# A change to a kernel

A Trainium2 kernel in Tile. Each change is traced through the code before it is run; then its result is given, and at the end why.

## The inputs

From the reference program:

~~~python
D_MODEL = 1024
BATCH = 1
SEQ = 512
DEPTH = 1
DEC_BATCH = 8
DEC_SEQ = 1
PAST_LEN = 1024
PAGE_SIZE = 128
HEAD_DIM = 64
R_HEADS = 8
R_WIDTH = R_HEADS * HEAD_DIM
DECAY_LORA = 64
ICLR_LORA = 64
GATE_LORA = 128
R_COLS = 3 * R_WIDTH + DECAY_LORA + ICLR_LORA + GATE_LORA
LNX_EPS = 64e-5
CONV_CH = 512
CONV_K = 31
SWA_GROUPS = ((128, 1), (512, 4), (2048, 16))
N_GROUPS = len(SWA_GROUPS)
G_HEADS = 4
A_WIDTH = N_GROUPS * G_HEADS * HEAD_DIM
Q_BLOCK = 128
ATTN_SCALE = HEAD_DIM ** -0.5
N_BRANCH = 3
D_FF = 2816
FFN_K = 3
OFF_R = 0
OFF_C = OFF_R + R_COLS
OFF_Q = OFF_C + 2 * CONV_CH
OFF_K = OFF_Q + A_WIDTH
OFF_V = OFF_K + A_WIDTH
OFF_GATE = OFF_V + A_WIDTH
IN_COLS = OFF_GATE + N_BRANCH * D_MODEL
ALPHA = (2 * DEPTH) ** 0.25
BETA = (8 * DEPTH) ** -0.25
LN_EPS = 1e-5
kernel_name = 'hybrid_rwkv7_conformer_dilated_swa_step'
~~~

The reference program's inputs, by name, type and shape:

~~~text
x_prompt: float32 [1, 512, 1024]
x_sample: float32 [8, 1, 1024]
state_shift: float32 [1, 8, 1, 1792]
state_wkv: float32 [1, 8, 8, 64, 64]
state_conv: float32 [1, 8, 30, 512]
cache_swa_a: float32 [1, 8, 128, 2, 4, 64]
cache_swa_b: float32 [1, 8, 512, 2, 4, 64]
cache_swa_c: float32 [1, 8, 1024, 2, 4, 64]
state_ffn: float32 [1, 8, 2, 5632]
w_in: float32 [1, 1024, 8192]
rwkv_mu: float32 [1, 1792]
rwkv_w0: float32 [1, 512]
rwkv_w_up: float32 [1, 64, 512]
rwkv_a0: float32 [1, 512]
rwkv_a_up: float32 [1, 64, 512]
rwkv_g_up: float32 [1, 128, 512]
rwkv_k_k: float32 [1, 512]
rwkv_k_a: float32 [1, 512]
rwkv_r_k: float32 [1, 8, 64]
rwkv_ln_g: float32 [1, 512]
rwkv_ln_b: float32 [1, 512]
w_rwkv_out: float32 [1, 512, 1024]
conv_dw: float32 [1, 31, 512]
conv_dw_b: float32 [1, 512]
conv_ln_g: float32 [1, 512]
conv_ln_b: float32 [1, 512]
w_conv_out: float32 [1, 512, 1024]
w_attn_out: float32 [1, 256, 1024]
gate_b: float32 [1, 3, 1024]
w_o: float32 [1, 1024, 1024]
ln1_g: float32 [1, 1024]
ln1_b: float32 [1, 1024]
w_ffn_in: float32 [1, 1024, 5632]
ffn_dw: float32 [1, 3, 5632]
ffn_dw_b: float32 [1, 5632]
w_ffn_out: float32 [1, 2816, 1024]
ln2_g: float32 [1, 1024]
ln2_b: float32 [1, 1024]
~~~

## The kernel

This version passes the check below. Parts that the changes do not touch are left out, as marked.

~~~python
import math
from collections import deque
from contextlib import ExitStack
import numpy as np
import concourse.bass as bass
import concourse.tile as tile
from concourse import mybir
F32 = mybir.dt.float32
F32R = mybir.dt.float32r
AF = mybir.ActivationFunctionType
ALU = mybir.AluOpType
AX = mybir.AxisListType
NT = 520
HB = 260
ALPHA = 2.0 ** 0.25
EXPC = math.exp(-0.5)
LN_EPS = 1e-5
GN_EPS = 64e-5
SCALE = 0.125
NEG = -1.0e30
R_ORDER = [12, 13, 4, 5, 6, 7, 0, 1, 2, 3, 8, 9, 10, 11]
G_ORDER = [1, 2, 0]
B_ORDER = [1, 2, 0]
N_EARLY = 0
N_R = 0
Z_ORDER = (R_ORDER[:N_R] + [c for j in range(4) for c in (18 + j, 14 + j)] + R_ORDER[N_R:]
# ... lines 27 to 31 left out
_PP = [('mu', 14), ('w0', 4), ('a0', 4), ('k_k', 4), ('k_a', 4), ('r_k', 4), ('gng', 4), ('gnb', 4),
# ... lines 33 to 38 left out
NPP = _o
# ... lines 40 to 43 left out
    def add(name, a):
        full = np.zeros((128, a.shape[1]), np.float32)
        full[:a.shape[0]] = a
        out.append((name, full))
# ... lines 48 to 62 left out
    row = (p % 32) // 2
# ... lines 64 to 77 left out
    def place(lst):
        off, o = {}, 0
        for n, a in lst:
            off[n] = (o, a.shape[1])
            o += a.shape[1]
        return off, np.concatenate([a for _, a in lst], 1).astype(np.float32)
    return place(plain) + place(out)
COFF, CST, ROFF, CSR = make_consts()
NCST, NCSR = CST.shape[1], CSR.shape[1]
IN_SHAPES = {
    'xT': (128, 8, NT), 'wz': (64, 128, 1024), 'wo': (8, 128, 1024), 'wfi': (44, 128, 1024),
    'wfo': (8, 128, 2816), 'wat': (8, 128, 256), 'wcv': (8, 128, 512), 'wrw': (8, 128, 512), 'lora': (3, 128, 512),
    'pp': (128, NPP), 'cst': (128, NCST), 'csr': (128, NCSR), 'sshift': (128, 14, 8), 'sconv': (128, 4, 8, 30),
# ... lines 91 to 93 left out
OUT_SHAPES = {
# ... lines 95 to 100 left out
def build(tc, nc, I, O):
    V, S, T, G = nc.vector, nc.scalar, nc.tensor, nc.gpsimd
    st = ExitStack()
    HP = 1000000
    NZ, NF, NL, NA = 18, 24, 10, 5
    PD, PA, PG = 3, 2, 3
    LOW = 100000
    AHEAD = (0, 5, 6)
    YG = 7
    GT2 = ()
    LQ = nc.gpsimd
    YK, YI, YL, YA = 20, 50, 8, 4
    def hp(more=0):
        return tc.high_priority(HP + more)
    cp = st.enter_context(tc.tile_pool(name="cp", bufs=1))
    wp = st.enter_context(tc.tile_pool(name="wp", bufs=2))
    pool = st.enter_context(tc.tile_pool(name="pool", bufs=NF))
    ph = ExitStack()
    sp = ph.enter_context(tc.tile_pool(name="sp", bufs=2))
    pd = st.enter_context(tc.tile_pool(name="pd", bufs=PD, space=bass.MemoryType.PSUM))
    pf = st.enter_context(tc.tile_pool(name="pf", bufs=3, space=bass.MemoryType.PSUM))
    dr = st.enter_context(tc.tile_pool(name="dr", bufs=2, space=bass.MemoryType.DRAM))
    def t2(name, shape=(128, NT), dt=F32):
        return pool.tile(list(shape), dt, tag="t2", name=name)
    def z2(name, shape=(128, NT), dt=F32):
        return pool.tile(list(shape), dt, tag="z", bufs=NZ, name=name)
    def l2(name, shape=(128, NT), dt=F32):
        return pool.tile(list(shape), dt, tag="l2", bufs=NL, name=name)
    def a2(name, shape=(128, NT), dt=F32):
        return pool.tile(list(shape), dt, tag="a2", bufs=NA, name=name)
    def fg(name):
        return pf.tile([128, 512], F32, tag="fg", bufs=PG, name=name)
    def fl(name):
        return pf.tile([128, 512], F32, tag="fl", bufs=PA, name=name)
    def act(out, in_, func=AF.Copy, **kw):
        return S.activation(out, in_, func, **kw)
    def tt(out, a, b, op):
        return V.tensor_tensor(out, a, b, op=op)
    def stt(out, a, s, b, op0=ALU.mult, op1=ALU.add):
        return V.scalar_tensor_tensor(out, a, s, b, op0=op0, op1=op1)
    def ts(out, a, s1, s2, op0=ALU.mult, op1=ALU.add):
        return V.tensor_scalar(out, a, s1, s2, op0=op0, op1=op1)
    otz, xiz = t2, t2
    H1, J1, H2, J2 = (1,), range(2,8), (0,1), (7,)
    W = ''
# ... lines 146 to 153 left out
    HS = (slice(0, HB), slice(HB, NT))
    def hact(out, ps, *a, **kw):
        for h in range(2):
            act(out[:, HS[h]], ps[h], *a, **kw)
    def htt(out, ps, b):
        for h in range(2):
            tt(out[:, HS[h]], ps[h], b[:, HS[h]], ALU.mult)
    def hstt(x, a, ps):
        for h in range(2):
            stt(x[:, HS[h]], x[:, HS[h]], a, ps[h])
    x_hi = cp.tile([128, 8, NT], F32R, tag="xh", name="x_hi")
    x_lo = cp.tile([128, 8, NT], F32R, tag="xl", name="x_lo")
    pp = cp.tile([128, NPP], F32, name="pp")
    cst = cp.tile([128, NCST], F32, name="cst")
    csr = cp.tile([128, NCSR], F32R, name="csr")
    def cache_pieces():
        for nm, rows, skip, cut in (('a', 127, 1, 127), ('b', 511, 1, 73), ('c', 1024, 0, 64)):
            for b in range(8):
                for r in range(0, rows, cut):
                    yield (O['o_c' + nm][b:b + 1, r * 512:(r + cut) * 512],
                           I['c' + nm][b:b + 1, (skip + r) * 512:(skip + r + cut) * 512])
    pieces = cache_pieces()
    def cache_step(n=1):
        for _ in range(n):
            pc = next(pieces, None)
            if pc is not None:
                nc.sync.dma_start(*pc)
    nload = [0]
    def split(hi, lo, src):
        act(hi, src)
        return tt(lo, src, hi.bitcast(F32), ALU.subtract)
    def split1(alloc, name, src):
        hi = alloc(f"{name}h", dt=F32R)
        lo = alloc(f"{name}l", dt=F32R)
        split(hi, lo, src)
        return hi, lo
    def parts(key, alloc, name, src):
        return (src,) if key in W else split1(alloc, name, src)
    def wload(src, n):
        raw = wp.tile([128, 8, 128], F32, tag="raw", bufs=2, name="raw")
        with tc.issue_after(x_load.ins):
            ins = nc.sync.dma_start(raw[:, :n].rearrange("p k m -> p (k m)"), src)
        nload[0] += 1
        if nload[0] > 1 and late:
            with tc.issue_after(ins.ins):
                late.popleft()()
        elif nload[0] > 6:
            with tc.issue_after(ins.ins):
                cache_step(2 if nload[0] % 3 == 0 else 1)
        return raw
    def wsplit(raw, n, where=None):
        if where is None:
            where = [[wp.tile([128, 8, 128], F32R, tag=t, name=t) for t in ("whi", "wlo")]]
        ks, k0 = [], 0
        for hi, lo in where:
            m = min(hi.shape[1], n - k0)
            if m > 0:
                split(hi[:, :m], lo[:, :m], raw[:, k0:k0 + m])
                ks += [(hi[:, k], lo[:, k]) for k in range(m)]
            k0 += m
        return ks
    def wunit(src, n, where=None):
        with hp():
            return wsplit(wload(src, n), n, where)
    def wz(*allocs):
        return [[alloc("wz", (128, 4, 128), F32R) for _ in range(2)] for alloc in allocs]
    late = deque()
    w0 = []
    with hp():
        whi0, wlo0 = [wp.tile([128, 8, 128], F32R, tag=t, name=t) for t in ("whi", "wlo")]
        raw0 = wp.tile([128, 8, 128], F32, tag="raw", bufs=2, name="raw")
        nload[0] += 1
        for k in range(8):
            xr = t2(f"xr{k}")
            x_load = nc.sync.dma_start(xr, I['xT'][:, k, :])
            if k < 2:
                q = slice(4 * k, 4 * k + 4)
                nc.sync.dma_start(raw0[:, q].rearrange("p k m -> p (k m)"), I['wz'][0][:, k * 512:k * 512 + 512])
                split(whi0[:, q], wlo0[:, q], raw0[:, q])
            split(x_hi[:, k, :], x_lo[:, k, :], xr)
            w0.append((whi0[:, k], wlo0[:, k]))
    def P(name, i=0, n=1):
        o = PPO[name] + i
        return pp[:, o:o + n]
    def C(name, rows=128):
        o, n = COFF[name]
        return cst[:rows, o:o + n]
    def R(name, rows=128):
        o, n = ROFF[name]
        return csr[:rows, o:o + n]
    ident = C('ident')
    XS = [(x_hi[:, k, :], x_lo[:, k, :]) for k in range(8)]
    sshift = sp.tile([128, 14, 8], F32, name="sshift", bufs=1)
    omu = sp.tile([128, 14], F32, name="omu", bufs=1)
    gbh = sp.tile([128, 24], F32, name="gbh", bufs=1)
    oma = sp.tile([128, 4], F32, name="oma", bufs=1)
    def load_pp():
        nc.sync.dma_start(pp, I['pp'])
        ts(omu, P('mu', 0, 14), -1.0, 1.0)
        V.tensor_scalar(gbh, P('gb', 0, 24), 0.5, None, op0=ALU.mult)
        ts(oma, P('k_a', 0, 4), -1.0, 1.0)
    def load_csr(o, n):
        raw = t2(f"csr{o}")[:, :n]
        nc.sync.dma_start(raw, I['csr'][:, o:o + n])
        act(csr[:, o:o + n], raw)
    lor = []
    def lora_load(l):
        raw = t2(f"lr{l}", (128, 4, 128))
        nc.sync.dma_start(raw.rearrange("p k m -> p (k m)"), I['lora'][l])
        lor.append(parts("l", lambda n, dt: t2(n, (128, 4, 128), dt), f"lw{l}", raw))
    def load_first():
        load_pp()
        nc.sync.dma_start(sshift, I['sshift'])
        if N_R:
            for l in range(3):
                lora_load(l)
    with tc.issue_after(x_load.ins):
        load_first()
    late.extend(lambda o=o: load_csr(o, NCSR // 2) for o in range(0, NCSR, NCSR // 2))
    if not N_R:
        late.extend(lambda l=l: lora_load(l) for l in range(3))
    late.append(lambda: nc.sync.dma_start(cst, I['cst']))
    epsb = cp.tile([128, 2], F32, name="epsb")
    V.memset(epsb[:, 0:1], LN_EPS)
    V.memset(epsb[:, 1:2], GN_EPS)
    last_mm, last_one, nmm, stages = [None], [None], [0], deque()
    def mm3(ps, w, X, first, last, halves):
        for i, h in enumerate(halves):
            for k, ((hi, lo), (xh, xl)) in enumerate(zip(w, X)):
                for q, (a, x) in enumerate(((hi, xh), (hi, xl), (lo, xh))):
                    with ExitStack() as es:
                        if last_mm[0] is not None:
                            es.enter_context(tc.issue_after(last_mm[0].ins))
                        nmm[0] += 1
                        if stages and nmm[0] >= NS:
                            es.enter_context(tc.issue_after(stages.popleft().ins))
                            nmm[0] = 0
                        last_mm[0] = T.matmul(ps[i], lhsT=a, rhs=x[:, HS[h]], start=first and k == 0 and q == 0,
                                              stop=last and k == len(w) - 1 and q == 2)
    def dps(n=2):
        return [pd.tile([128, 512], F32, tag="d", name="ps")[:, :HB] for h in range(n)]
    def densemm(ps, w, X, first=True, last=True, halves=(0, 1)):
        with tc.high_priority(-LOW):
            mm3(ps, w, X, first, last, halves)
    def dense(w, X):
        ps = dps()
        densemm(ps, w, X)
        return ps
    zi = [0]
    def zchunk():
        i = zi[0]
        zi[0] += 1
        w = w0 if i == 0 else wunit(I['wz'][i], 8)
        return dense(w, XS)
    def mmh(name, lhsT, X, psl=None, start=True, stop=True, rows=128):
        r = []
        if len(X) == 1:
            lhsT = lhsT.bitcast(F32)
        for h in range(2):
            p_ = fg(f"{name}{h}") if psl is None else psl[h]
            for i, x in enumerate(X):
                T.matmul(p_[:rows, :HB], lhsT=lhsT, rhs=x[:, HS[h]], start=start and i == 0,
                         stop=stop and i == len(X) - 1)
            r.append(p_)
        return r
    CY = []
    ZM, CU, qkv, mg, ks = {}, [], {}, [], []
    XR, XC, XA, XM = [], [], [], []
    OT = []
    inv = []
    last_m = [None]
    shp = sp.tile([128, 14, 9], F32, name="shp", bufs=1)
    smp = sp.tile([128, 6, 4, 8], F32, name="smp", bufs=1)
    pct = sp.tile([128, 4, 8], F32, name="pct", bufs=1)
    def rchunk(c):
        psv = zchunk()
        ze = z2(f"ze{c}")
        zm = z2(f"zm{c}")
        with hp():
            hact(ze, psv)
            hact(zm, psv, AF.Identity, scale=omu[:, c:c + 1])
        stt(zm[:, 1:512], ze[:, 0:511], P('mu', c), zm[:, 1:512])
        stt(zm[:, 512:520], sshift[:, c, :], P('mu', c), zm[:, 512:520])
        G.tensor_copy(shp[:, c, :], ze[:, 511:520])
        return zm
    def lora(l, p, X, out, *a, **kw):
        for h in range(2):
            ps = fg("lor")[:, :HB]
            wx = ((0, 0), (0, 1), (1, 0))[:2 * len(X) - 1]
            for i, (w, x) in enumerate(wx):
                T.matmul(ps, lhsT=lor[l][w][:, p, :], rhs=X[x][:, HS[h]], start=i == 0, stop=i == len(wx) - 1)
            act(out[:, HS[h]], ps, *a, **kw)
    gs, bdv = [], []
    gt2 = l2
    sqkv = sp.tile([128, 18, 8], F32, name="sqkv", bufs=1)
    stat = [sp.tile([128, 2, 4, 2, 4], F32, name=f"stat{f}", bufs=1) for f in range(2)]
    OF = [[], []]
    def tok(x, i, fam):
        return x[:, i * 128:(i + 1) * 128] if fam == 0 else x[:, i:512:4]
    def res(x, i):
        return x[:, i * 130:i * 130 + 128]
    def hact_res(out, ps):
        for h in range(2):
            act(out.rearrange("p (i n) -> p i n", i=4)[:, :, h * 65:h * 65 + 65],
                ps[h].rearrange("p (n i) -> p i n", i=4))
    def queue(mms):
        prev = None
        for mm in mms:
            with ExitStack() as es:
                if prev is not None:
                    es.enter_context(tc.issue_after(prev.ins))
                prev = mm()
        return prev
    def scores(fam, i):
        ps = [fl("s").rearrange("p (a b) -> p a b", a=2) for a in range(2)]
        lo = 128 if (fam == 0 and i == 0) else 0
        def mm(a, pr, g):
            o = a * 64
            if fam == 0:
                return lambda: T.matmul(ps[a][:, pr, lo:256], lhsT=qkv[0][0][pr][o:o + 64, i * 128:(i + 1) * 128],
                                        rhs=qkv[0][1][pr][o:o + 64, (i - 1) * 128 + lo:(i + 1) * 128],
                                        start=True, stop=True)
            return lambda: T.matmul(ps[a][:, pr, g * 128:(g + 1) * 128], lhsT=res(qkv[1 + g][0][pr], i)[o:o + 64],
                                    rhs=res(qkv[1 + g][1][pr], i)[o:o + 64], start=True, stop=True)
        with hp(), ExitStack() as es:
            if last_po[0] is not None:
                es.enter_context(tc.issue_after(last_po[0].ins))
            queue(mm(a, pr, g) for pr in range(2) for g in ((1, 0) if fam else (0,)) for a in (1, 0))
        mk = C('maskB' if fam else 'maskA')
        out = [a2("sc", (128, 2, 256)) for a in range(2)]
        for pr in range(2):
            for a in range(2):
                s, hd = out[a], 2 * pr + a
                V.tensor_tensor_reduce(s[:, pr, lo:], ps[a][:, pr, lo:], mk[:, lo:], -SCALE, 3.0e38, ALU.add, ALU.min,
                                       stat[fam][:, fam, i, 0, hd:hd + 1])
                act(s[:, pr, lo:], s[:, pr, lo:], AF.Exp, scale=-1.0, bias=stat[fam][:, fam, i, 0, hd:hd + 1],
                    accum_out=stat[fam][:, fam, i, 1, hd:hd + 1])
        return out
    last_po = [None]
    def values(fam, i, s, VT):
        kbs = (1,) if (fam == 0 and i == 0) else (0, 1)
        PTs = []
        for pr in range(2):
            pt = fl("pt").rearrange("p (a b c) -> p a b c", a=2, b=2)
            PT = a2("PT", (128, 2, 2, 128))
# ... lines 399 to 401 left out
            if pr:
                V.tensor_copy(PT[:, :, kbs[0]:], pt[:, :, kbs[0]:])
            else:
                act(PT[:, :, kbs[0]:], pt[:, :, kbs[0]:])
            PTs.append(PT)
        po = fg("po")
        with hp():
            last_po[0] = queue((lambda pr=pr, a=a, kb=kb: T.matmul(
                po[a * 64:a * 64 + 64, pr * 128:pr * 128 + 128], lhsT=VT(kb, 2 * pr + a), rhs=PTs[pr][:, a, kb, :],
                start=kb == kbs[0], stop=kb == 1)) for pr in ((1, 0) if fam else (0, 1)) for kb in kbs for a in range(2))
        for pr in range(2):
            act(tok(OF[fam][pr], i, fam), po[:, pr * 128:pr * 128 + 128])
    def exchange(fam, t):
        a = [stat[0][:, fam, t].rearrange("p q h -> p (q h)"),
             stat[1][32 * t:32 * t + 32, fam].rearrange("p i q h -> p i (q h)")]
        G.dma_start(a[1 - fam], a[fam])
    def family(fam, VT):
        for i in range(4):
            s = scores(fam, i)
            yield YA
            values(fam, i, s, VT(i))
            if fam == 0:
                exchange(0, i)
            yield YA
    def spread(q):
        ex = sp.tile([128, 2, 32, 2], F32, tag="ex", name="ex")
        src = smp[:, q].rearrange("p a b -> p (a b)")
        tt(ex, src[:, None, :, None].to_broadcast([128, 2, 32, 2]),
           C('pm')[:, None, None, :].to_broadcast([128, 2, 32, 2]), ALU.mult)
        ps = fl("spr")
        T.matmul(ps[:, :64], lhsT=ex.rearrange("p a b c -> p (a b c)"), rhs=C('E'), start=True, stop=True)
        return ps
    def stream_rwkv():
# ... lines 435 to 452 left out
        for p in range(4):
            g = t2(f"g{p}")
            lora(2, p, gx, g)
            gd = dr.tile([128, NT], F32, tag=f"gd{p}", bufs=1, name=f"gd{p}")
# ... lines 457 to 459 left out
        for p in range(4):
# ... lines 461 to 465 left out
            ex = act(P1[p][:, :, 1:65], cs[p][:, 0:512].rearrange("p (s j) -> p s j", j=64), AF.Exp, scale=-EXPC)
            with tc.issue_after(ex.ins):
                act(smp[:, 1, p, :], cs[p][:, 512:520], AF.Exp, scale=-EXPC)
            act(cs[p][:, 0:512], cs[p][:, 0:512], AF.Exp, scale=EXPC)
# ... lines 470 to 480 left out
        for p in range(4):
            mmh("n8", R('hz')[:, 96 - 32 * p:194 - 32 * p], sqs[p], psl=n8, start=p == 0, stop=p == 3, rows=98)
        rn = t2("rn", (98, NT))
        for h in range(2):
            act(rn[:, HS[h]], n8[h][:98, :HB], AF.Sqrt)
            V.tensor_scalar(rn[:, HS[h]], rn[:, HS[h]], 1e-12, None, op0=ALU.max)
            V.reciprocal(rn[:, HS[h]], rn[:, HS[h]])
        rn = parts("i", lambda n, dt: t2(n, (98, NT), dt), "rn", rn)
        yield 8
        def seg(x, sb):
            return x[:, sb * 256:sb * 256 + 256].rearrange("p (s j) -> p s j", j=64)
        dX = [[dr.tile([128, 4, 512], F32, tag=f"d{i}{sb}", bufs=1, name=f"d{i}{sb}") for i in range(4)]
              for sb in range(2)]
        vd = dr.tile([128, 4, NT], F32, tag="vd", bufs=1, name="vd")
        scr = dr.tile([2, 2, 2, 16, 1024], F32, tag="scr", bufs=1, name="scr")
        scx = dr.tile([2, 2, 16, 64, 64], F32, tag="scx", bufs=1, name="scx")
        sct = dr.tile([2, 2, 16, 1024], F32, tag="sct", bufs=1, name="sct")
# ... lines 498 to 504 left out
        NB = {}
        for p in range(4):
# ... lines 507 to 509 left out
            for h in range(2):
                stt(kk[:, HS[h]], k[:, HS[h]], P('k_k', p), rb[h][:, :HB], ALU.mult, ALU.mult)
            k1 = t2(f"k1{p}")
            ts(k1, a, P('k_a', p), oma[:, p:p + 1])
# ... lines 514 to 518 left out
            for sb in range(2):
                bk = t2(f"bk{p}{sb}", (128, 4, 2, 64))
                kr = t2(f"kr{p}{sb}", (128, 4, 2, 64))
                cc = slice(sb * 4, sb * 4 + 4)
                pin = seg(cs[p], sb)
                for o in (0, 64):
                    h = slice(o, o + 64)
                    tt(bk[h, :, 1 - o // 64, :], seg(b, sb)[h], pin[h], ALU.mult)
                    tt(bk[h, :, o // 64, :], seg(k1, sb)[h], pin[h], ALU.mult)
# ... lines 528 to 564 left out
            for h in range(2):
                ps = fg("bs")
                q = p * 32
                for i, x in enumerate(rk):
                    T.matmul(ps[:98, :HB], lhsT=R('hz')[:, 96 - q:194 - q].bitcast(x.dtype), rhs=x[:, HS[h]],
                             start=i == 0, stop=i == len(rk) - 1)
                act(bsv[q:q + 2, HS[h]], ps[q:q + 2, :HB])
            yield YK
        bd = dr.tile([128, NT], F32, tag="bd", bufs=1, name="bd")
        G.dma_start(bd, bsv)
        bdv.extend((bd, vd))
        nd = sp.tile([128, 32, 32], F32, tag="nd", bufs=1, name="nd")
        G.dma_start(nd.rearrange("p i j -> p (i j)"), scr.rearrange("a b s c e -> (a b s c) e"))
        xd = sp.tile([128, 32, 32], F32, tag="xd", bufs=1, name="xd")
# ... lines 579 to 601 left out
        XI = {}
        for sb in range(2):
            T1 = t2("T1", (128, 16, 32))
            X = [xiz(f"X{sb}{i}", (128, 4, 2, 64)) for i in range(2)]
# ... lines 606 to 640 left out
        L = {}
        heads = [(p, par) for p in range(4) for par in range(2)]
        def stage(k, n, ins):
            if n >= C0 and k in SG:
                stages.append(ins)
        def reload(n):
            sb, c = n // 4, n % 4
            L[n] = [t2(f"rl{i}", (128, 4, 128)) for i in range(4)]
            for x, d in zip(L[n], dX[sb]):
                LQ.dma_start(x, d[:, :, c * 128:(c + 1) * 128])
            vc = sp.tile([128, 4, 64], F32, tag="vc", name="vc")
            LQ.dma_start(vc, vd[:, :, n * 64:n * 64 + 64])
            L[n].append(vc)
        for sb in range(2):
            for c in range(4):
                first = sb == 0 and c == 0
                n = sb * 4 + c
                A_ = lambda par, p: L[n][par][:, p]
                B_ = lambda p: L[n][2][:, p]
                K_ = lambda p, i: L[n][3][:, p, i * 64:i * 64 + 64]
                X_ = lambda p: XI[sb][p // 2][:, c, p % 2, :]
# ... lines 662 to 677 left out
                for p, par in heads:
                    o, r = par * 64, 64 - par * 64
                    ins = T.matmul(psq[r:r + 64, p * 64:(p + 1) * 64], lhsT=A_(par, p)[o:o + 64, 0:64],
                                   rhs=sv_[o:o + 64, p, par, :], start=p == 0, stop=first and p == 3)
                pso = fg("o")
                if not first:
                    for p, par in heads:
                        o, r = par * 64, 64 - par * 64
# ... lines 686 to 692 left out
                qs = sp.tile([128, 256], F32, tag="qs", name="qs")
# ... lines 694 to 710 left out
                for p, par in heads:
                    o = par * 64
                    ins = T.matmul(pso[o:o + 64, p * 64:p * 64 + 64], lhsT=sv_[:, p, par, :],
                                   rhs=A_(par, p)[:, 64:128], start=first and p == 0, stop=p == 3)
                stage('o', n, ins)
                Sn = sp.tile([128, 4, 64], F32, tag="S", name="S")
                pstv = pst[:, :256].rearrange("p (a b) -> p a b", a=4)
                pcb = pct[:, :, sb * 4 + c, None].to_broadcast([128, 4, 64])
                if first:
                    tt(Sn, pstv, pcb, ALU.mult)
                else:
                    tt(Sn, pstv, Sst, ALU.add)
                    tt(Sn, Sn, pcb, ALU.mult)
# ... lines 724 to 730 left out
    def stream_gn():
# ... lines 732 to 736 left out
        for h in range(2):
            sl = slice(h * 256, 256 + h * 264)
            n = 256 + h * 8
            if h:
                yield ('w', 'o1')
                yield ('w', 'samp')
            def hl(key, name, src, rows=128):
                if key in W:
                    return (src,)
                x = [gt2(f"{name}{i}", (rows, n), F32R) for i in range(2)]
                split(x[0], x[1], src)
                return x
            def mmx(ps, lhsT, x, start=True, stop=True):
                for i, v in enumerate(x):
                    T.matmul(ps, lhsT=lhsT.bitcast(v.dtype), rhs=v, start=start and i == 0,
                             stop=stop and i == len(x) - 1)
            v8 = fl("v8")
            for p in range(4):
# ... lines 755 to 783 left out
    def stream_rsamp():
        yield ('w', 'b1')
        sv = sp.tile([128, 6, 64], F32, name="sv", bufs=1)
        for q in range(5):
            act(sv[:, q, :], spread(q)[:, :64])
        ps = spread(5)
        for vh in range(2):
            act(sv[vh * 64:vh * 64 + 64, 5, 0:32], ps[vh * 64:vh * 64 + 64, vh * 32:vh * 32 + 32])
        so = sp.tile([128, 32], F32, name="so", bufs=1)
        for q in range(4):
# ... lines 794 to 797 left out
            def kb(i):
                return sv[:, i:i + 1, :].to_broadcast([128, 8, 64])
            sa = sp.tile([128, 8], F32, tag="sa", name="sa")
# ... lines 801 to 811 left out
        ps = fl("sot")
# ... lines 813 to 821 left out
    def stream_conv():
        accs = []
        cps = sp.tile([128, 4, 8], F32, name="cps", bufs=1)
# ... lines 825 to 850 left out
        for j in range(4):
            for h in range(2):
                sl = slice(h * HB, (h + 1) * HB)
                stt(accs[j][:, sl], pm[h][:, :HB], -1.0 / 512, accs[j][:, sl])
        pv = [fl(f"cv{h}") for h in range(2)]
        for j in range(4):
            sq = l2(f"csq{j}")
            act(sq, accs[j], AF.Square)
            if j:
                tt(cq, cq, sq, ALU.add)
            else:
                cq = sq
        mmh("cv", R('ones'), parts("b", l2, "cq", cq), psl=pv)
        rs = l2("crs")
        for h in range(2):
            sl = slice(h * HB, (h + 1) * HB)
            act(rs[:, sl], pv[h][:, :HB], AF.Sqrt, bias=epsb[:, 0:1], scale=1.0 / 512)
        V.reciprocal(rs, rs)
        yield 6
# ... lines 870 to 875 left out
    def stream_attn():
# ... lines 877 to 880 left out
        VB = {}
        def vb(i):
            if i not in VB:
                ps = fl("vt")
                for g in range(2):
                    for p in range(2):
                        T.transpose(ps[:, g * 256 + p * 128:g * 256 + p * 128 + 128],
                                    res(qkv[1 + g][2][p], i), ident)
                VB[i] = a2(f"vb{i}", (128, 2, 256))
                act(VB[i], ps.rearrange("p (a b) -> p a b", a=2))
            return lambda kb, hd: VB[i][:, kb, hd * 64:hd * 64 + 64]
# ... lines 892 to 896 left out
        VA = []
# ... lines 898 to 908 left out
        for f in range(2):
            m, l = stat[f][:, :, :, 0], stat[f][:, :, :, 1]
            mx = sp.tile([128, 4, 4], F32, tag="mx", name="mx")
            e = sp.tile([128, 2, 4, 4], F32, tag="me", name="me")
# ... lines 913 to 932 left out
    def stream_asamp():
        yield ('w', 'q0')
        srq = sp.tile([128, 3, 64], F32, name="srq", bufs=1)
        srk = sp.tile([128, 6, 64], F32, name="srk", bufs=1)
        for q in range(9):
            ex = sp.tile([128, 4, 16, 2], F32, tag="ex", name="ex")
# ... lines 939 to 942 left out
            T.matmul(ps[:, :64], lhsT=ex.rearrange("p a b c -> p (a b c)"), rhs=C('E'), start=True, stop=True)
            act(srq[:, q, :] if q < 3 else srk[:, q - 3, :], ps[:, :64])
        scr_ = sp.tile([128, 83], F32, name="scr_", bufs=1)
        for i in range(10):
            yield 2
            kx = l2("kx", (128, 8, 64))
            G.dma_start(kx.rearrange("p a b -> p (a b)"), I['kx'][i])
            g = 0 if i < 4 else (1 if i < 8 else 2)
            tt(kx, kx, srq[:, g:g + 1, :].to_broadcast([128, 8, 64]), ALU.mult)
            V.tensor_reduce(scr_[:, i * 8:i * 8 + 8], kx, axis=AX.X, op=ALU.add)
        tmp3 = sp.tile([128, 3, 64], F32, name="tmp3", bufs=1)
# ... lines 954 to 956 left out
        sml = sp.tile([128, 4], F32, name="sml", bufs=1)
        V.tensor_reduce(sml[:, 0:1], scr_, axis=AX.X, op=ALU.max)
        ps = fl("smx")
        T.transpose(ps[0:1, :128], sml[:, 0:1], ident)
        mxr = sp.tile([1, 2, 128], F32, name="mxr", bufs=1)
# ... lines 962 to 964 left out
        ps = fl("smb")
# ... lines 966 to 968 left out
        ps = fl("sml")
        T.matmul(ps[:, 0:1], lhsT=C('selsum'), rhs=sml[:, 2:3], start=True, stop=True)
        V.reciprocal(sml[:, 3:4], ps[:, 0:1])
        osum = sp.tile([128, 64], F32, name="osum", bufs=1)
        tt(tmp3, srk[:, 3:6, :], scr_[:, 80:83, None].to_broadcast([128, 3, 64]), ALU.mult)
        V.tensor_reduce(osum, tmp3.rearrange("p a b -> p b a"), axis=AX.X, op=ALU.add)
        for i in range(10):
# ... lines 976 to 979 left out
            os2 = sp.tile([128, 64], F32, tag="os2", name="os2")
# ... lines 981 to 983 left out
        ps = fl("sao")
# ... lines 985 to 990 left out
    def stream_dense():
# ... lines 992 to 1012 left out
        def group(g):
            kinds = []
            qkv[g] = kinds
            for t in range(3):
                prs = []
                kinds.append(prs)
                for p in range(2):
# ... lines 1020 to 1022 left out
                    if g == 0:
# ... lines 1024 to 1026 left out
                        if t:
                            G.dma_start(O['o_ka'][t - 1, p], x[:, 384:512])
                    else:
                        with hp():
                            hact_res(x, psv)
# ... lines 1032 to 1038 left out
        def gate(br, j):
            psv = zchunk()
            gt = (t2 if br == B_ORDER[0] and j in GT2 else z2)(f"gt{br}{j}")
            with hp():
                hact(gt, psv, AF.Tanh, scale=0.5, bias=gbh[:, br * 8 + j:br * 8 + j + 1])
            return gt
        outs = {2: ('wat', XA, 2, 'XA'), 1: ('wcv', XC, 4, 'XC'), 0: ('wrw', XR, 4, 'XR')}
        def branch(i, js, na):
# ... lines 1047 to 1053 left out
            for j in js:
                gt = ahead[j] if j < len(ahead) else gate(br, j)
                w = wunit(I[wn][j], n)
                pb = dense(w, X)
                if i == 0:
                    mg.append(gt)
                if i == 2:
                    XM.append((t2(f"m{j}h", dt=F32R), t2(f"m{j}l", dt=F32R)))
                with hp():
                    for h in range(2):
                        stt(gt[:, HS[h]], gt[:, HS[h]], 1.0, pb[h], ALU.add, ALU.mult)
                for sl in HS if i == 2 and j == 7 else (slice(0, NT),):
                    if i:
                        tt(mg[j][:, sl], mg[j][:, sl], gt[:, sl], ALU.add)
                    if i == 2:
                        hi, lo = [x[:, sl] for x in XM[j]]
                        act(hi, mg[j][:, sl], scale=0.5)
                        last_m[0] = stt(lo, mg[j][:, sl], 0.5, hi.bitcast(F32), ALU.mult, ALU.subtract)
                yield 6.5 + 0.8 * n
        yield from group(G_ORDER[0])
# ... lines 1074 to 1079 left out
    def run(streams):
        streams, off = zip(*streams)
        clock = [0.0] * len(streams)
        waits = [None] * len(streams)
        posted = {}
        live = set(range(len(streams)))
        while live:
            ok = [i for i in live if waits[i] is None or waits[i] in posted]
            i = min(ok, key=lambda n: (max(clock[n], posted.get(waits[n], 0.0)), n))
            if waits[i] is not None:
                clock[i] = max(clock[i], posted[waits[i]])
                waits[i] = None
            with ExitStack() as es:
                es.enter_context(tc.high_priority(-off[i][0]))
                if inv and off[i][1]:
                    es.enter_context(tc.issue_after(inv[0].ins))
                r = next(streams[i], None)
            if r is None:
                live.discard(i)
            elif isinstance(r, tuple):
                if r[0] == 'w':
                    waits[i] = r[1]
                else:
                    posted[r[1]] = clock[i]
            else:
                clock[i] += r
    run([(stream_rwkv(), (0, 0)), (stream_gn(), (0, 0)), (stream_attn(), (0, 0)), (stream_asamp(), (10000, 1)), (stream_conv(), (20000, 1)),
         (stream_rsamp(), (0, 1)), (stream_dense(), (0, 0))])
    ph.close()
    rp = st.enter_context(tc.tile_pool(name="rp", bufs=1))
    def proj_ln(units, X, nF, nA, nE, gate, nG, wq, wm, res, lg, lb, out, l2):
        def ones(ps, x, first, last):
            for i, v in enumerate(x):
                ins = T.matmul(ps[:, :HB], lhsT=R('ones'), rhs=v, start=first and i == 0, stop=last and i == 1)
            return ins
        def add(ps, src, whole, first, last, name):
            if whole:
                return T.matmul(ps[:, :HB], lhsT=R('ones').bitcast(F32), rhs=src, start=first, stop=last)
            d = [l2(f"{name}{i}", (128, HB), F32R) for i in range(2)]
            last_dve[0] = split(d[0], d[1], src)
            return ones(ps, d, first, last)
        sums = {}
        def into(key, src, own):
            if key not in sums:
                sums[key] = [src, own]
                return
            x, mine = sums[key]
            if not mine:
                sums[key] = [l2("ls", (128, HB)), True]
            last_dve[0] = tt(sums[key][0], x, src, ALU.add)
        us = {}
        def product(j, halves):
            if j not in us:
                us[j] = units(j)
            ps = dps(len(halves))
            for i, (w, k0) in enumerate(us[j]):
                with ExitStack() as es:
                    if behind:
                        skip[0] -= 1
                        if skip[0] < 0:
                            es.enter_context(tc.issue_after(behind.pop().ins))
                    densemm(ps, w, X[k0:k0 + len(w)], i == 0, i == len(us[j]) - 1, halves)
            return ps
        behind, skip = [], [nG]
        cn, s1, s2 = {}, {}, {}
        def head(h, js, sa, ps):
            for j in js:
                y = res[j][:, HS[h]]
                if ps is None:
                    p_ = product(j, (h,))[0]
                else:
                    p_ = ps[h]
                with hp(4000 - 1000 * h):
# ... lines 1153 to 1157 left out
        def shift(h, sa):
            with hp(3000 - 1000 * h):
                cn[h] = l2("cn", (128, HB))
                act(cn[h], sa[:, :HB], AF.Copy, scale=-1.0 / (128 * nA))
                s1[h], s2[h] = fl(f"ld{h}"), fg(f"lv{h}")
                for j in range(nE, 8):
                    y = res[j][:, HS[h]]
                    stt(y, y, ALPHA, cn[h])
            with hp(2000 - 1000 * h):
                for j in range(nA):
                    y = res[j][:, HS[h]]
                    tt(y, y, cn[h], ALU.add)
                    sq = l2("lsq", (128, HB))
                    act(sq, y, AF.Square)
                    into(("q", h), sq, True)
        def tail(h):
            for j in range(nA, 8):
                p_ = product(j, (h,))[0]
                y = res[j][:, HS[h]]
                with hp(4000 - 1000 * h):
                    if j < nE:
                        stt(y, y, ALPHA, p_)
                        last_dve[0] = tt(y, y, cn[h], ALU.add)
                    else:
                        last_dve[0] = tt(y, y, p_, ALU.add)
                with hp(3500 - 1000 * h):
                    sq = l2("lsq", (128, HB))
                    act(sq, y, AF.Square)
                    if j < 7:
# ... lines 1187 to 1195 left out
        def rstd(h):
            with hp(6000 - 1000 * h):
                m2 = l2("lm2", (128, HB))
                rs[h] = rsd = l2("lrs", (128, HB))
                act(m2, s1[h][:, :HB], AF.Square, scale=1.0 / 1024)
                stt(rsd, s2[h][:, :HB], 1.0 / 1024, m2, ALU.mult, ALU.subtract)
                act(rsd, rsd, AF.Sqrt, bias=epsb[:, 0:1])
                rc[h] = V.reciprocal(rsd, rsd)
                for j in range(nS):
                    y = res[j][:, HS[h]]
                    stt(y, s1[h][:, :HB], -1.0 / 1024, y)
        def finish(h, js, after=None):
            with hp(6000 - 1000 * h):
                for j in js:
                    y = res[j][:, HS[h]]
                    if j >= nS:
                        with tc.issue_after(rc[h].ins):
                            stt(y, s1[h][:, :HB], -1.0 / 1024, y)
                    with ExitStack() as es:
                        if after is not None:
                            es.enter_context(tc.issue_after(after.ins))
                        rc[h] = stt(y, y, P(lg, j), rs[h], ALU.mult, ALU.mult)
                    act(y, y, AF.Identity, bias=P(lb, j))
                    out(j, h, y)
        last_dve = [None]
        if nF:
# ... lines 1222 to 1235 left out
            finish(1, range(8))
        else:
            for h in range(2):
                sa = fl(f"lm{h}")
# ... lines 1240 to 1243 left out
                finish(h, range(8))
    rr = []
    for j in range(8):
        xr = rp.tile([128, NT], F32, name=f"r{j}")
        G.dma_start(xr, I['xT'][:, j, :])
        rr.append(xr)
    h_hi = cp.tile([128, 8, NT], F32R, tag="xh", name="h_hi")
    h_lo = cp.tile([128, 8, NT], F32R, tag="xl", name="h_lo")
    XH = [(h_hi[:, j, :], h_lo[:, j, :]) for j in range(8)]
    def ln1_out(j, h, y):
        split(h_hi[:, j, HS[h]], h_lo[:, j, HS[h]], y)
    def wo_unit(j):
        q = j - nF1
        where = wz(z2, z2) if 2 <= q < 6 else wz(t2, t2) if q == 6 else wz(a2, a2) if q == 7 else None
        with ExitStack() as es:
            if j:
                es.enter_context(tc.issue_after(last_m[0].ins))
            return [(wunit(I['wo'][j], 8, where), 0)]
    proj_ln(wo_unit, XM, nF1, nF1 or 4, nE1, 8, nG1, wq1, wm1, rr, 'l1g', 'l1b', ln1_out, l2)
    sff = rp.tile([128, 44, 8, 2], F32, name="sff")
    nc.sync.dma_start(sff, I['sffn'])
    nc.sync.dma_start(O['o_ffs'], sff)
    sfs = rp.tile([128, 44, 8], F32, name="sfs")
    nu = rp.tile([128, 44, 10], F32, name="nu")
    fw = P('fdw', 0, 132).rearrange("p (c k) -> p c k", k=3)
    stmp = t2("stmp", (128, 44, 8))
    tt(stmp, sff[:, :, :, 0], fw[:, :, 0:1].to_broadcast([128, 44, 8]), ALU.mult)
    tt(sfs, sff[:, :, :, 1], fw[:, :, 1:2].to_broadcast([128, 44, 8]), ALU.mult)
    tt(sfs, sfs, stmp, ALU.add)
    XF = []
    ft = [t2] * NF + [a2] * NA + [l2] * NL + [z2] * (44 - NF - NL - NA)
    FT = [(ft[i], ft[43 - i]) for i in range(22)]
    def ffn_taps(c, u, y):
        G.tensor_copy(nu[:, c, :], u[:, 510:520])
        tt(y[:, 512:520], y[:, 512:520], sfs[:, c, :], ALU.add)
        stt(y[:, 1:512], u[:, 0:511], P('fdw', c * 3 + 1), y[:, 1:512])
        stt(y[:, 2:512], u[:, 0:510], P('fdw', c * 3 + 0), y[:, 2:512])
    def ffn_evac(c, u, y, ps, halves):
        with hp():
            for h, p_ in zip(halves, ps):
                act(u[:, HS[h]], p_)
            for h, p_ in zip(halves, ps):
                act(y[:, HS[h]], p_, AF.Identity, scale=P('fdw', c * 3 + 2), bias=P('fdb', c))
    early = []
    for i in range(NH):
        early.append((wunit(I['wfi'][i], 8, (wz(t2, a2) if i > 3 else wz(z2, z2)) if i >= 2 else None), z2("fu"), z2("fy")))
    for h in range(2):
        for i in range(NH):
            w, u, y = early[i]
            ps = dps(1)
            with ExitStack() as es:
                if h == 0 and i >= NG:
                    es.enter_context(tc.issue_after(last_one[0].ins))
                densemm(ps, w, XH, halves=(h,))
            ffn_evac(i // 2 + 22 * (i % 2), u, y, ps, (h,))
    def ffn_chunk(c, i):
        if i < NH:
            _, u, y = early[i]
        else:
            u, y = z2("fu"), z2("fy")
            ffn_evac(c, u, y, dense(wunit(I['wfi'][i], 8), XH), (0, 1))
        ffn_taps(c, u, y)
        return y
    for i in range(22):
        yg = ffn_chunk(i, 2 * i)
        act(yg, yg, AF.Silu)
        yu = ffn_chunk(22 + i, 2 * i + 1)
        tt(yg, yg, yu, ALU.mult)
        hi, lo = [t(f"f{i}", dt=F32R) for t in FT[i]]
        split(hi, lo, yg)
        XF.append((hi, lo))
    nc.sync.dma_start(O['o_ffn'], nu)
    wb = [cp.tile([128, 4, 8, 128], F32R, tag=t, name=f"w{t}") for t in ("xh", "xl")]
    def fo_units(j):
        r = []
        for i, (k0, n) in enumerate(((0, 8), (8, 8), (16, 6))):
            q = 3 * j + i - 20
            r.append((wunit(I['wfo'][j][:, k0 * 128:(k0 + n) * 128], n,
                            [[wb[0][:, q], wb[1][:, q]]] if q >= 0 else None), k0))
        return r
    def ln2_out(j, h, y):
        nc.sync.dma_start(O['yT'][j][:, HS[h]], y)
    proj_ln(fo_units, XF, 6, 6, 6, gate2, nG2, wq2, wm2, rr, 'l2g', 'l2b', ln2_out, z2)
    st.close()
def pack(inp):
    f = {k: np.asarray(v) for k, v in inp.items()}
    c_ = np.ascontiguousarray
    d = {}
    x = np.concatenate([f['x_prompt'][0], f['x_sample'][:, 0]], 0)
    d['xT'] = c_(x.T.reshape(8, 128, NT).transpose(1, 0, 2))
    def wt(w):
        k, n = w.shape[0] // 128, w.shape[1] // 128
        return w.reshape(k, 128, n, 128).transpose(2, 1, 0, 3)
    d['wz'] = c_(wt(f['w_in'][0])[Z_ORDER].reshape(64, 128, 1024))
    d['wo'] = c_(wt(f['w_o'][0]).reshape(8, 128, 1024))
    order = [c for i in range(22) for c in (i, 22 + i)]
    d['wfi'] = c_(wt(f['w_ffn_in'][0])[order].reshape(44, 128, 1024))
    d['wfo'] = c_(wt(f['w_ffn_out'][0]).reshape(8, 128, 2816))
    d['wat'] = c_(wt(f['w_attn_out'][0]).reshape(8, 128, 256))
    d['wcv'] = c_(wt(f['w_conv_out'][0]).reshape(8, 128, 512))
    d['wrw'] = c_(wt(f['w_rwkv_out'][0]).reshape(8, 128, 512))
    z64 = np.zeros((64, 512), np.float32)
    d['lora'] = c_(np.stack([np.concatenate([f['rwkv_w_up'][0], z64], 0),
                             np.concatenate([z64, f['rwkv_a_up'][0]], 0), f['rwkv_g_up'][0]]))
    def col(v):
        return v.reshape(-1, 128).T
    cols = {
        'mu': col(f['rwkv_mu'][0]), 'w0': col(f['rwkv_w0'][0]), 'a0': col(f['rwkv_a0'][0]),
        'k_k': col(f['rwkv_k_k'][0]), 'k_a': col(f['rwkv_k_a'][0]), 'r_k': col(f['rwkv_r_k'][0].reshape(512)),
        'gng': col(f['rwkv_ln_g'][0]), 'gnb': col(f['rwkv_ln_b'][0]),
        'cdw': f['conv_dw'][0].T.reshape(4, 128, 31).transpose(1, 0, 2).reshape(128, 124),
        'cdb': col(f['conv_dw_b'][0]), 'clg': col(f['conv_ln_g'][0]), 'clb': col(f['conv_ln_b'][0]),
        'gb': col(f['gate_b'][0].reshape(3072)), 'l1g': col(f['ln1_g'][0]), 'l1b': col(f['ln1_b'][0]),
        'fdw': f['ffn_dw'][0].T.reshape(44, 128, 3).transpose(1, 0, 2).reshape(128, 132),
        'fdb': col(f['ffn_dw_b'][0]), 'l2g': col(f['ln2_g'][0]), 'l2b': col(f['ln2_b'][0]),
    }
    d['pp'] = c_(np.concatenate([cols[n] for n, _ in _PP], 1))
    d['cst'] = CST
    d['csr'] = CSR
    d['sshift'] = c_(f['state_shift'][0, :, 0].T.reshape(14, 128, 8).transpose(1, 0, 2))
    d['sconv'] = c_(f['state_conv'][0].transpose(2, 0, 1).reshape(4, 128, 8, 30).transpose(1, 0, 2, 3))
# ... lines 1365 to 1379 left out
def unpack(o):
# ... lines 1381 to 1389 left out
    def heads(a):
        n = a.shape[-1]
        return a.reshape(2, 2, 2, 64, n).transpose(4, 0, 1, 2, 3).reshape(1, 1, n, 2, 4, 64)
# ... lines 1393 to 1395 left out
    sam = [np.concatenate([o['o_c' + n].reshape(8, r, 2, 4, 64), new[i]], 1)[None]
           for i, (n, r) in enumerate((('a', 127), ('b', 511), ('c', 1024)))]
    nu = o['o_ffn'].transpose(2, 1, 0).reshape(10, 5632)
    fp = nu[None, None, 0:2]
# ... lines 1400 to 1403 left out
def kernel(**inputs):
    import concourse.bacc as _bacc
    from concourse.bass_utils import run_bass_kernel_spmd as _run
    packed = pack(inputs)
    nc = _bacc.Bacc("TRN2", target_bir_lowering=False, num_devices=1)
    arrays, ins, outs = {}, {}, {}
    for name, shape in IN_SHAPES.items():
# ... lines 1411 to 1413 left out
        ins[name] = nc.dram_tensor(f"in_{name}_dram", shape, F32, kind="ExternalInput").ap()
    for i, (name, shape) in enumerate(OUT_SHAPES.items()):
        outs[name] = nc.dram_tensor(f"out_{i}_dram", shape, F32, kind="ExternalOutput").ap()
    with tile.TileContext(nc, schedule_with_timeline_sim=True) as tc:
        build(tc, nc, ins, outs)
    r = _run(nc, [arrays], core_ids=[0])
    return unpack({name: r.results[0][f"out_{i}_dram"] for i, name in enumerate(OUT_SHAPES)})
~~~

## The check

Each version is built for the chip and then run in the instruction-level simulator with its race detector on. The run must end, and the outputs must be finite and agree with the reference within bounds. A version can fail by a data race, a semaphore race, a deadlock, NaN or inf, wrong values, a read of memory that it has not written, or a refusal by the build. The simulator fills memory that was never written with NaN and refuses most reads of bytes that still belong to an earlier tile. Tile gives a tile its slot at its first write; tiles of one tag take their slots in the order in which the code first writes them, while other ready work may be reordered; a deadlock over slots is found when the kernel is built.

## Change 1, to the kernel above

~~~diff
--- before.py
+++ after.py
@@ -298,6 +298,32 @@
     def dense(w, X):
         ps = dps()
         densemm(ps, w, X)
+        return ps
+    def dense_form(form, w, X, sm):
+        if form == "rows":
+            ps = out = dps()
+            cut = HS
+            two = pd.tile([128, 512], F32, tag="d", name="ps")[:, :HB]
+            pieces_ = [(0, slice(0, 64)), (0, slice(64, 128))]
+        else:
+            bank = [pd.tile([128, 512], F32, tag="d", name="ps") for h in range(2)]
+            ps = [bank[0][:, :HB], bank[1][:, form - HB:form]]
+            out, cut = [ps[0], bank[1][:, :form]], [slice(0, HB), slice(2 * HB - form, 2 * HB)]
+            pieces_ = [(h, slice(0, 128)) for h in range(2)]
+        last = len(w) - 1
+        with tc.high_priority(-LOW):
+            for k, ((hi, lo), (xh, xl)) in enumerate(zip(w, X)):
+                for q, (a, x) in enumerate(((hi, xh), (hi, xl), (lo, xh))):
+                    for h, r in pieces_:
+                        with tc.issue_after(last_mm[0].ins):
+                            nmm[0] += 1
+                            last_mm[0] = T.matmul(two if r.start else out[h], lhsT=a[r], rhs=x[r, cut[h]],
+                                                  start=k == 0 and q == 0, stop=k == last and q == 2)
+        if form == "rows":
+            densemm(ps[1:], w, X, halves=(1,))
+            act(sm[:, :HB], two)
+            tt(sm[:, :HB], sm[:, :HB], ps[0], ALU.add)
+            ps = [sm[:, :HB], ps[1]]
         return ps
     zi = [0]
     def zchunk():
@@ -1301,7 +1327,9 @@
             _, u, y = early[i]
         else:
             u, y = z2("fu"), z2("fy")
-            ffn_evac(c, u, y, dense(wunit(I['wfi'][i], 8), XH), (0, 1))
+            form = {8: 512, 9: "rows", 10: 384}.get(i)
+            w = wunit(I['wfi'][i], 8)
+            ffn_evac(c, u, y, dense(w, XH) if form is None else dense_form(form, w, XH, u), (0, 1))
         ffn_taps(c, u, y)
         return y
     for i in range(22):
~~~

### Trace

1. The diff, hunk by hunk.
- Hunk 1, branch `form == "rows"`: three PSUM tiles of tag "d" in pool `pd` (two from `dps()`, one named `two`). Half 0 is computed as two 64-row contractions, rows 0:64 into `out[0]` and rows 64:128 into `two`. Half 1 goes through `densemm`. The two parts are summed in `sm[:, :HB]`.
- Hunk 1, numeric branch: two [128, 512] tiles `bank`. `bank[0][:, :260]` takes columns 0:260. `bank[1][:, :form]` takes columns `520 - form`:520. The returned view is `bank[1][:, form - HB:form]`.
- Hunk 2: `ffn_chunk` selects form 512 for i=8, "rows" for i=9 and 384 for i=10, and passes `u` as `sm`.

2. Are the new paths reached? The line that sets `NH` is left out. The new code runs only for `i >= NH`, so each form is traced as if it is reached. `last_mm[0]` was set by earlier `mm3` calls, so `last_mm[0].ins` exists. `stages` is only popped in `mm3`. The extra `nmm` counts only move when a NoSync edge is placed.

3. Form 512 (i=8, c=4). Does the view returned for half 1 hold columns 260:520?
- `cut[1] = slice(520-512, 520)` = 8:520, 512 columns.
- `out[1] = bank[1][:, :512]`: 512 fp32 = 2048 bytes, exactly one bank. The Trainium skill, PSUM — Partial Sum Buffer, limits one matmul output to one bank of 512 fp32, and this meets it exactly.
- Bank column j holds token 8+j. `ps[1] = bank[1][:, 252:512]` holds tokens 260 to 519, which is `HS[1]`.
- `r = slice(0, 128)`, `r.start` is 0, so the conditional picks `out[h]` and the undefined name `two` is never evaluated.
- The rhs starts at element 8 (byte 32) with an even count. The moving size of 512 is the stated maximum for all dtypes.
The indices agree.

4. Form 384 (i=10, c=5).
- `cut[1]` = 136:520, and `out[1] = bank[1][:, :384]`.
- `ps[1] = bank[1][:, 124:384]` holds tokens 136+124 = 260 to 519.
- All 260 columns read were written by the matmuls. Columns 384:512 are neither written nor read.

5. Accumulation flags with interleaved halves. The order is now k, q, h.
- k=0, q=0: h=0 `start=True` into bank[0], h=1 `start=True` into bank[1].
- k=3, q=1: neither flag.
- k=7, q=2: `stop=True` on both.
Could the second start clear the first group's written-bits? A start clears only the bank that holds the output. The two tiles are full-bank, live at the same time and separate, so each group has its own bank. Each gets 24 matmuls: hi·xh, hi·xl, lo·xh for 8 k-tiles, the same sum as `mm3`.

6. Form "rows" (i=9, c=26): operands. `w[k] = (hi[:, k], lo[:, k])`, each [128, 128].
- Piece 0: `a[0:64]`, `x[0:64, 0:260]` into `out[0]`.
- Piece 1: `a[64:128]`, `x[64:128, 0:260]` into `two`.
Stationary and moving operands start at the same partition (0 or 64), as the row tile position requires. The output covers all 128 partitions from 0. The operands are F32R at K=64, with the output at partition 0 and an even width of 260. The Trainium skill does not list a rule for F32R with 64-row tiles. Plain slices at 0 and 64 match the tile positions it allows, so a refusal is possible but not indicated.

7. Row tiles and bank conflict. The two pieces alternate on TensorE and can run concurrently, being in different row groups. The Trainium skill, PSUM — Partial Sum Buffer, warns that different row tiles must not write one bank at the same time. The target is `two if r.start else out[h]`: rows 64:128 go to `two`, rows 0:64 to `ps[0]`. These are distinct live tiles, so they sit in different banks.
- Neighbours on TensorE: the following `densemm(ps[1:], ...)` writes a third bank with full 128 rows.
- The preceding chunk's matmuls wrote other tiles. Reuse of their slots waits on their release, which follows the ScalarE readers of those tiles.
No bank receives two row tiles.

8. `densemm(ps[1:], w, X, halves=(1,))`. In `mm3`, `for i, h in enumerate(halves)` gives i=0, h=1. It writes `ps[1:][0]`, which is the original `ps[1]`, from `x[:, HS[1]]`. The start and stop flags are the defaults, True. This is half 1, complete.

9. Slots of tag "d": `PD = 3`. Do three live tiles fit? First-write order for i=9 is `ps[0]`, `two`, `ps[1]`.
- Chunk 8 holds two slots, A and B, released after `ffn_evac` reads them on ScalarE. Those reads depend only on chunk 8's matmuls and on slots for `u`, `y` of chunk 8.
- `ps[0]` takes free slot C, `two` waits for A, `ps[1]` waits for B. Chunk 8's matmuls are all ahead in the `last_mm` chain, so both slots free.
- Chunk 10: bank[0] needs a slot from chunk 9. `two` frees after `act(sm[:, :HB], two)`, `ps[0]` after the `tt`, `ps[1]` after `ffn_evac`. None of these waits on chunk 10's matmuls.
- Interleaving makes chunks 8 and 10 need both banks from their second matmul on. Both come from earlier chunks' evacuation.
PSUM total stays 3 + 2 + 3 = 8 banks.

10. Do tag "z" or the weight tags close a cycle? `u` is still first written before `y` (the `act` into `sm`, then `ffn_evac`), and the count of "z" tiles is unchanged. That `act` lies outside `hp()`, which shifts priority only. `wunit` for chunk 10 needs a "whi" slot freed by chunk 8's matmuls, and chunk 11's split needs chunk 9's matmuls finished. Those need slots A and B, freed by chunk 8's evacuation, which is traced earlier than that split. Tile finds an order for this.

11. The sum in `sm = u`.
- `act(sm[:, :HB], two)` writes u[:, 0:260] from PSUM on ScalarE.
- `tt(sm, sm, ps[0], ALU.add)` runs on VectorE with one PSUM input, within the limit of one.
- `ffn_evac` h=0: `act(u[:, HS[0]], p_)` with `p_ = u[:, :260]`, an exact in-place copy, as in `act(yg, yg, AF.Silu)`. Its input was written by the two lines above.
- `act(y[:, HS[0]], p_, AF.Identity, scale=..., bias=...)` reads the same sum from SBUF.
- h=1 writes u[:, 260:520] from `ps[1]`.
`ffn_taps` then finds all 520 columns of `u` and `y` written. Tile tracks the ScalarE to VectorE to ScalarE dependencies on `u`. The split sum changes only the rounding order in fp32.

12. Weighing. The indices of both wide forms are right, every group has its own bank and start flag, and three slots cover the three tiles. The riskiest new access is the pair of 64-row matmuls, closed by `two if r.start else out[h]`. The residual risks are a build rule on F32R operands at 64 rows or 512 columns, and a slot deadlock at full use of "d". The forecast is a pass.

Verdict before the run: it passes the check (chance of passing: 72 in 100).

### Result

The version passed the check.

## Why change 1 passed

A near version failed with a data race:

~~~text
PsumBankConflict: PSUM bank conflict (core 0): PE WRITE(ps_9183) and the earlier PE WRITE(ps_9183) both use PSUM bank 1, partitions 0-31, and nothing orders them: the earlier instruction is PE instruction #5466 and engine PE is only synchronized with PE instructions through #5464. PSUM collision: two Tensor Engine matmuls from different row tiles (stationary operands at SBUF partitions 64 and 0, tiling mode 64x128) write the same PSUM bank quadrant (partitions 0-127 and 0-127) without ordering. The PE array runs different row tiles of one tiling mode concurrently; on trn2 this is NRT error 1004 (PSUM_COLLISION) at 4 or more fp32 columns per matmul and silently wrong sums at 1-2 columns.
[cut]
~~~

From that version to this one (the hunks that bear on the fault; one other is left out):

~~~diff
--- before.py
+++ after.py
@@ -300,31 +300,29 @@
         densemm(ps, w, X)
         return ps
-    def dense_form(form, w, X):
-        if isinstance(form, int):
+    def dense_form(form, w, X, sm):
+        if form == "rows":
+            ps = out = dps()
+            cut = HS
+            two = pd.tile([128, 512], F32, tag="d", name="ps")[:, :HB]
+            pieces_ = [(0, slice(0, 64)), (0, slice(64, 128))]
+        else:
             bank = [pd.tile([128, 512], F32, tag="d", name="ps") for h in range(2)]
             ps = [bank[0][:, :HB], bank[1][:, form - HB:form]]
-            out, cut, order = [ps[0], bank[1][:, :form]], [slice(0, HB), slice(2 * HB - form, 2 * HB)], None
-        else:
-            ps = out = dps()
-            cut = HS
+            out, cut = [ps[0], bank[1][:, :form]], [slice(0, HB), slice(2 * HB - form, 2 * HB)]
+            pieces_ = [(h, slice(0, 128)) for h in range(2)]
         last = len(w) - 1
         with tc.high_priority(-LOW):
             for k, ((hi, lo), (xh, xl)) in enumerate(zip(w, X)):
                 for q, (a, x) in enumerate(((hi, xh), (hi, xl), (lo, xh))):
-                    if form == "rows":
-                        parts_ = [(h, slice(64 * r, 64 * r + 64), slice(0, 128)) for h, r in ((0, 0), (1, 1), (1, 0), (0, 1))]
-                    elif form == "cols":
-                        parts_ = [(h, slice(0, 128), slice(64 * c, 64 * c + 64)) for h in range(2) for c in range(2)]
-                    else:
-                        parts_ = [(h, slice(0, 128), slice(0, 128)) for h in range(2)]
-                    for h, r, c in parts_:
-                        with ExitStack() as es:
-                            if last_mm[0] is not None:
-                                es.enter_context(tc.issue_after(last_mm[0].ins))
+                    for h, r in pieces_:
+                        with tc.issue_after(last_mm[0].ins):
                             nmm[0] += 1
-                            e = form == "rows"
-                            last_mm[0] = T.matmul(out[h][c], lhsT=a[r, c], rhs=x[r, cut[h]],
-                                                  start=k == 0 and q == 0 and (not e or r.start == 64 * h),
-                                                  stop=k == last and q == 2 and (not e or r.start != 64 * h))
+                            last_mm[0] = T.matmul(two if r.start else out[h], lhsT=a[r], rhs=x[r, cut[h]],
+                                                  start=k == 0 and q == 0, stop=k == last and q == 2)
+        if form == "rows":
+            densemm(ps[1:], w, X, halves=(1,))
+            act(sm[:, :HB], two)
+            tt(sm[:, :HB], sm[:, :HB], ps[0], ALU.add)
+            ps = [sm[:, :HB], ps[1]]
         return ps
     zi = [0]
~~~

The easiest place to break was the "rows" form, where TensorE alternates matmuls whose stationary operands start at SBUF partitions 0 and 64. The deciding rule stands in the Trainium skill, PSUM — Partial Sum Buffer: different row tiles may not write one bank at the same time, and software has to keep them apart. The message states the same rule and agrees with the page.

The near version sent every piece to `out[h][c]`, in the order `((0, 0), (1, 1), (1, 0), (0, 1))`. The second and third pieces both write `out[1]`, from rows 64:128 and then rows 0:64. `tc.issue_after` fixes only the issue order. The message shows this: two writes of `ps_9183` in bank 1, with "stationary operands at SBUF partitions 64 and 0". It does not name `h`. The pair is likely those two pieces, since they are the first back-to-back writes of one tile from different row tiles.

The passing version closes it with `two if r.start else out[h]`. Rows 64:128 always go to `two`, rows 0:64 always go to `out[0]`, and these are separate full-bank tiles of tag "d". Half 1 goes through `densemm` with 128 rows into a third tile, and the two partial sums meet in `sm` by `act` and `tt`. A run on the chip: not run.

The trace in hindsight. Step 7 decided it, with `two if r.start else out[h]`.

Step 2 rested on the left-out line that sets `NH`. The near version's 64x128 conflict on a `ps_` tile makes it likely that its "rows" form was reached, but the hunk that gives that form its i is left out there. That i=9 reaches `dense_form` is therefore likely, not shown, and the message says nothing about i=8.

Step 6 was a guess about F32R with 64 rows: the near version built and ran such matmuls, and this version passed. The end of step 10, "Tile finds an order for this", was asserted rather than traced; the build found no slot deadlock with `PD` at 3. The 512-column doubt is settled only if i=8 is reached. The pass settles nothing about the chip.

To carry over. When a contraction is split into 64-row pieces, list for each matmul its stationary start partition and its PSUM tile, and check that no PSUM bank quadrant is written from two row tiles of one tiling mode with only issue order between them. Then count the tiles live at once against the slots of the tag.
